# A change to a kernel

A Trainium2 kernel in Tile for eight cores. Each change is traced through the code before it is run; then its result is given, and at the end why.

## The inputs

From the reference program:

~~~python
D_MODEL = 1024
BATCH = 1
SEQ = 2048
DEPTH = 2
HEAD_DIM = 64
GRID_W = 64
NQ_A = 4
NKV_A = 2
NQ_B = 4
NKV_B = 2
NH_C = 4
NQ_D = 4
NKV_D = 2
DIFF_DIM = HEAD_DIM // 2
BRANCH_W = 4 * HEAD_DIM
D_MIX = 4 * BRANCH_W
D_IN = (2 * NQ_A + 2 * NKV_A) * HEAD_DIM + (2 * NQ_B + 2 * NKV_B) * HEAD_DIM + 4 * NH_C * HEAD_DIM + (2 * NQ_D + 2 * NKV_D) * 2 * DIFF_DIM
Q_BLOCK = 128
WINDOW = 128
NA_KH = 8
NA_KW = 16
ROPE_THETA = 10000.0
EPS = 1e-6
NEG_INF = -1e30
kernel_name = "hybrid_parallel_heads_encoder"
_drawn_inputs = setup_float32
def setup_float32(seed: int = 0) -> dict:
    key = jax.random.key(0)
    ks = jax.random.split(key, 14)
    f32 = jnp.float32
    nrm = lambda k, shp: jax.random.normal(k, shp, dtype=f32)
    return {
        "x": nrm(ks[0], (BATCH, SEQ, D_MODEL)),
        "norm_g": 1.0 + 0.02 * nrm(ks[1], (DEPTH, D_MODEL)),
        "w_in": nrm(ks[2], (DEPTH, D_MODEL, D_IN)) * D_MODEL ** -0.5,
        "w_out": nrm(ks[3], (DEPTH, D_MIX, D_MODEL)) * D_MIX ** -0.5,
        "qn_a": 1.0 + 0.02 * nrm(ks[4], (DEPTH, HEAD_DIM)),
        "kn_a": 1.0 + 0.02 * nrm(ks[5], (DEPTH, HEAD_DIM)),
        "sink_b": 0.5 * nrm(ks[6], (DEPTH, NQ_B)),
        "rpb_c": 0.1 * nrm(ks[7], (DEPTH, NH_C, 2 * NA_KH - 1, 2 * NA_KW - 1)),
        "lam_q1": 0.1 * nrm(ks[8], (DEPTH, DIFF_DIM)),
        "lam_k1": 0.1 * nrm(ks[9], (DEPTH, DIFF_DIM)),
        "lam_q2": 0.1 * nrm(ks[10], (DEPTH, DIFF_DIM)),
        "lam_k2": 0.1 * nrm(ks[11], (DEPTH, DIFF_DIM)),
        "subln_d": 1.0 + 0.02 * nrm(ks[12], (DEPTH, 2 * DIFF_DIM)),
        "final_g": 1.0 + 0.02 * nrm(ks[13], (D_MODEL,)),
    }
def setup_float32(seed=0):
    import zlib
    import numpy as np
    out = dict(_drawn_inputs(seed))
    spreads = {}
    factors = {'norm_g': 4.137,
     'qn_a': 8.0,
     'kn_a': 8.0,
     'sink_b': 8.0,
     'rpb_c': 8.0,
     'lam_k1': 4.473,
     'subln_d': 8.0,
     'final_g': 2.742}
    for name, (base, spread) in spreads.items():
        noise = np.random.default_rng([zlib.crc32(name.encode()), seed]).standard_normal(out[name].shape)
        drawn = base * np.exp(spread * noise) if base else spread * noise
        out[name] = __import__('jax').numpy.asarray(drawn.astype(out[name].dtype))
    for name, factor in factors.items():
        out[name] = (out[name] * factor).astype(out[name].dtype)
    return out
def setup_inputs():
    return {k: jnp.asarray(v).astype(jnp.bfloat16) for k, v in setup_float32(0).items()}
~~~

## The kernel

This version passes the check below. Parts that the changes do not touch are left out, as marked.

~~~python
import math
import numpy as np
import concourse.bass as bass
from concourse import mybir
AF = mybir.ActivationFunctionType
OP = mybir.AluOpType
AX = mybir.AxisListType
BF, F16, F32 = mybir.dt.bfloat16, mybir.dt.float16, mybir.dt.float32
S, D, HD = 2048, 1024, 64
EPS = 1e-6
RG = [list(range(8))]
MASKED = -1.0e30
GOFF, GLEN = 640, 1344
GROUPS = {
    "ka": (256, 256), "kd": (2816, 256), "kb": (1024, 256), "kc": (1792, 512),
    "qa": (0, 256), "qd": (2560, 256), "qb": (768, 256), "qc": (1536, 256),
    "ga": (512, 256), "gb": (1280, 256), "gc": (2304, 256), "gd": (3072, 256),
}
def input_shard_spec():
    return {"x": (None, ("core_a", "core_b", "hbm"), None)}
def _rope_tables():
    t = np.arange(S)
    f = np.float32
    def cs(pos, d):
        inv = np.power(f(10000.0), -np.arange(0, d, 2, dtype=f) / f(d)).astype(f)
        ang = pos.astype(f)[:, None] * inv[None, :]
        c, s = np.cos(ang).astype(f), np.sin(ang).astype(f)
        return np.concatenate([c, c], 1), np.concatenate([-s, s], 1)
# ... lines 29 to 50 left out
def kernel(tc, ins, outs):
    import ml_dtypes
    nc = tc.nc
    V, A, G, T = nc.vector, nc.scalar, nc.gpsimd, nc.tensor
# ... lines 55 to 60 left out
    gp = nc.dram_tensor("rpb_lin", [8, GLEN], BF)
    evb = nc.dram_tensor("evb", [8, 128, 2 * 768], F16)
    ET = mybir.EngineType
    LSTART = (20, 14)
    QROW = (0, 32, 96, 64)
    def bc(ap, shape):
        return ap.to_broadcast(shape)
# ... lines 68 to 71 left out
        tc.manual_schedule(engines={ET.SP}),
    ):
        NB = {"T": 2, "S": 1, "acc": 1, "M": 1}
        def bank(tag, shape, dtype=F32, name=None):
            return ps.tile(shape, dtype, name=name or tag, tag=tag, bufs=NB[tag])
        rr = [0]
        cycle = ["TSTM"]
        def anybank(shape, dtype, name):
            rr[0] += 1
            return bank(cycle[0][rr[0] % len(cycle[0])], shape, dtype, name)
        xb = {}
        x32 = {}
        for t in range(2):
            xb[t] = wk.tile([128, D], BF, name="xb", tag="h", bufs=3)
            nc.scalar.dma_start(out=xb[t][:], in_=ins["x"][0, t * 128:(t + 1) * 128, :])
        def load_gain(src):
            g_ = cst.tile([128, D], BF, name="gain", tag="gain")
            nc.sync.dma_start(out=g_[:], in_=src.partition_broadcast(128))
            return g_
# ... lines 91 to 94 left out
        def load_w(l, names):
            if "ka" in names:
                wall[:] = [cst.tile([128, 8 * 3328], BF, name="wall", tag="W"), 0]
            for g in names:
                o, n = GROUPS[g]
                w = wall[0][:, wall[1]:wall[1] + 8 * n].rearrange("p (k c) -> p k c", k=8)
                wall[1] += 8 * n
                loaded.append(nc.sync.dma_start(out=w, in_=ins["w_in"][l][:, o:o + n].rearrange("(k p) c -> p k c", p=128)))
                wtiles[g] = w
        def load_wo(l):
            w = cst.tile([128, 8, D], BF, name="wo", tag="wo")
            nc.sync.dma_start(out=w[:], in_=ins["w_out"][l].rearrange("(k p) c -> p k c", p=128))
            return w
        names = list(GROUPS)
        load_w(0, names[:2])
        rope = cst.tile([128, 2, 320], F32, name="rope")
        nc.sync.dma_start(out=rope[:], in_=rope_d[bass.ds(pid * 256, 256), :].rearrange("(t p) c -> p t c", p=128))
        def bload(name, n):
            t_ = cst.tile([128, n], BF, name=name + "_b")
            src = ins[name]
            src = src[:] if len(src.shape) == 1 else src.rearrange("l n -> (l n)")
            nc.sync.dma_start(out=t_[:], in_=src.partition_broadcast(128))
            return t_
        qn, kn = bload("qn_a", 128), bload("kn_a", 128)
        smalls = [bload(n, 64) for n in ("lam_q1", "lam_k1", "lam_q2", "lam_k2")], bload("subln_d", 128), bload("sink_b", 8)
        load_w(0, names[2:6])
        def late_loads(after):
            w0 = len(loaded)
            load_w(0, names[6:])
            for d in loaded[w0:]:
                tc.add_manual_dep(d.ins, after.ins.name, mybir.DependencyInfo(mybir.DependencyClass.Sync, mybir.DependencyReason.DATA), reason="exchange first")
            m = cst.tile([128, 2, 1152], BF, name="mask")
            nc.sync.dma_start(out=m[:], in_=mask_d[bass.ds(pid, 1)].rearrange("o p t c -> p (o t) c"))
            return m
        ident = cst.tile([128, 128], F16, name="ident")
        G.memset(ident[:], 0.0)
        G.affine_select(out=ident[:], in_=ident[:], pattern=[[-1, 128]], compare_op=OP.not_equal, fill=1.0, base=0, channel_multiplier=1)
        flip = cst.tile([128, 128], BF, name="flip")
        G.memset(flip[:], 0.0)
        G.affine_select(out=flip[:], in_=flip[:], pattern=[[1, 128]], compare_op=OP.not_equal, fill=1.0, base=-127, channel_multiplier=1)
        one1 = cst.tile([128, 1], F16, name="one1")
        G.memset(one1[:], 1.0)
        mhalf = cst.tile([128, 8], F32, name="mhalf")
        G.memset(mhalf[:], -0.5)
        def rsqrt(out, ss, n, width):
            t_ = wk.tile([128, 8], F32, name="rsq", tag="rsq", bufs=4)
            G.tensor_scalar(t_[:, 0:width], ss, 1.0 / n, EPS, op0=OP.mult, op1=OP.add)
            G.tensor_tensor(out, t_[:, 0:width], mhalf[:, 0:width], op=OP.pow)
        payall = cst.tile([128, 2, 644], F16, name="payall")
        paybll = cst.tile([128, 2, 768], F16, name="paybll")
        V.memset(payall[:], 1.0)
        ktok, QA, QD = {}, {}, {}
        for t in range(2):
            ktok[t] = cst.tile([128, 384], F16, name=f"ktok{t}")
# ... lines 149 to 151 left out
            QA[t] = cst.tile([128, 4, 128], F16, name=f"QA{t}")
            QD[t] = cst.tile([128, 2, 2, 128], F16, name=f"QD{t}")
            V.memset(QA[t][:], 0.0)
            V.memset(QD[t][:], 0.0)
        ev = cst.tile([128, 16, 644], F16, name="ev")
        at = {}
        def build_at(l):
            tab = cst.tile([128, 2, 4, 64], F32, name="atab", tag="atab")
            for i, (gain, sc) in enumerate(((qn, 0.125), (kn, 1.0))):
                g_ = gain[:, l * 64:(l + 1) * 64]
                V.scalar_tensor_tensor(tab[:, :, 2 * i, :], rope[:, :, 0:64], sc, bc(g_.unsqueeze(1), [128, 2, 64]), op0=OP.mult, op1=OP.mult)
                gv = g_.rearrange("p (u two h) -> p u two h", two=2, h=16)
                for t in range(2):
                    for hf in range(2):
                        V.scalar_tensor_tensor(
                            tab[:, t, 2 * i + 1, :].rearrange("p (u two h) -> p u two h", two=2, h=16)[:, :, hf, :],
                            rope[:, t, 64:128].rearrange("p (u two h) -> p u two h", two=2, h=16)[:, :, hf, :],
                            sc, gv[:, :, 1 - hf, :], op0=OP.mult, op1=OP.mult)
            at[l] = tab
        dq = cst.tile([128, 2, 64], F32, name="dq")
        nlam = cst.tile([128, 2], F32, name="nlam")
        gsub = {}
        sink = cst.tile([128, 8], F32, name="sink")
        def small_consts(lq1, lk1, lq2, lk2, subln, sinkb):
            V.tensor_scalar(dq[:], rope[:, :, 256:320], 32 ** -0.5, None, op0=OP.mult)
            lt = cst.tile([128, 2, 64], F32, name="lt")
            le = cst.tile([128, 2, 2], F32, name="le")
            V.tensor_mul(lt[:, 0, :], lq1[:], lk1[:])
            V.tensor_mul(lt[:, 1, :], lq2[:], lk2[:])
            V.reduce_sum(le[:], lt[:].rearrange("p i (l d) -> p i l d", l=2), axis=AX.X)
            A.activation(le[:], le[:], AF.Exp)
            V.tensor_sub(nlam[:], le[:, 1, :], le[:, 0, :])
            for l in range(2):
                li = 0.8 - 0.6 * math.exp(-0.3 * l)
                V.tensor_scalar(nlam[:, l:l + 1], nlam[:, l:l + 1], -li, None, op0=OP.add)
                gs = cst.tile([128, 64], F32, name=f"gsub{l}")
                V.tensor_scalar(gs[:], subln[:, l * 64:(l + 1) * 64], 0.5 * (1.0 - li), None, op0=OP.mult)
                gsub[l] = gs
            V.tensor_copy(sink[:], sinkb[:])
        def bias_table():
            zt = wk.tile([8, GLEN], BF, name="zt", tag="sm", bufs=3)
            G.memset(zt[:], 0.0)
            nc.sync.dma_start(out=gp[:], in_=zt[:])
            for l in range(2):
                dst = gp[l * 4:l * 4 + 4, GOFF - 464:GOFF - 464 + 960].rearrange("h (a b) -> h a b", b=64)[:, :, 1:32]
                nc.sync.dma_start(out=dst, in_=ins["rpb_c"][l])
        bias_tiles = {}
        def bias_steps(l):
            raws = []
            for t in range(2):
                bias_tiles[t] = cst.tile([128, 4, 768], BF, name=f"bias{t}", tag=f"bias{t}")
            def one(hd):
                raw = wk.tile([128, 896], BF, name="rawb", tag="sm", bufs=3)
                nc.sync.dma_start(out=raw[:], in_=bass.AP(gp, (l * 4 + hd) * GLEN + GOFF - 384 - 127, [[1, 128], [1, 896]]))
                raws.append(raw)
            def two(hd):
                for c in range(2):
                    fp = anybank([128, 448], F32, "flipb")
                    T.matmul(fp[:], lhsT=flip[:], rhs=raws[hd][:, c * 448:(c + 1) * 448], start=True, stop=True)
                    for t in range(2):
                        o = 128 * (1 - t)
                        lo, hi = max(o, c * 448), min(o + 768, (c + 1) * 448)
                        V.scalar_tensor_tensor(bias_tiles[t][:, hd, lo - o:hi - o], fp[:, lo - c * 448:hi - c * 448], 8.0,
                                               mask[:, t, 384 + lo - o:384 + hi - o], op0=OP.mult, op1=OP.add)
            one(0)
            for hd in range(4):
                if hd < 3:
                    one(hd + 1)
                yield
                two(hd)
                yield
        hT = {}
        gate = {}
        qs1, qs2 = {}, {}
        mix = {}
        def norm_rstd(x):
            junk = wk.tile([128, D], BF, name="junk", tag="mT", bufs=1)
            ss = wk.tile([128, 1], F32, name="ss", tag="ss")
            A.activation(junk[:], x, AF.Square, accum_out=ss[:])
            r = wk.tile([128, 1], F32, name="rstd", tag="rstd")
            rsqrt(r[:], ss[:], D, 1)
            return r
        def make_h(t, x, ng):
            r = norm_rstd(x)
            yield
            h = wk.tile([128, D], F16, name="h", tag="h", bufs=3)
            V.scalar_tensor_tensor(h[:], x, r[:], ng[:], op0=OP.mult, op1=OP.mult)
            pt = anybank([128, 8, 128], F16, "hTp")
            for k in range(8):
                T.transpose(pt[:, k, :], h[:, k * 128:(k + 1) * 128], ident[:])
            o = cst.tile([128, 8, 128], F16, name=f"hT{t}", tag=f"hT{t}")
            V.tensor_copy(o[:], pt[:])
            hT[t] = o
            yield
        def proj(t, g):
            n = GROUPS[g][1]
            p = anybank([128, n], F32, "z_" + g)
            for k in range(8):
                T.matmul(p[:], lhsT=hT[t][:, k, :], rhs=wtiles[g][:, k, :], start=(k == 0), stop=(k == 7))
            return p
        def rot(z, ctab, stab, units, half):
            w = units * 2 * half
            m = ctab.shape[1] // (2 * half)
            t1 = wk.tile([128, 256], F32, name="rt1", tag="rt1")
            t2 = wk.tile([128, 256], F32, name="rt2", tag="rt2")
# ... lines 257 to 261 left out
            for hf in range(2):
                if m == 1:
                    sv = bc(stab.rearrange("p (two h) -> p two h", two=2)[:, hf, :].unsqueeze(1), [128, units, half])
                    V.tensor_tensor(tv[:, :, hf, :], zv[:, :, 1 - hf, :], sv, op=OP.mult)
                else:
                    sv = bc(stab.rearrange("p (m two h) -> p m two h", two=2, h=half)[:, :, hf, :].unsqueeze(1), [128, nrep, m, half])
                    V.tensor_tensor(
# ... lines 269 to 271 left out
        def head_rs(z, nh):
            sq = wk.tile([128, 256], F32, name="sq", tag="th")
            A.activation(sq[:, 0:nh * 64], z, AF.Square)
            ss = wk.tile([128, 4], F32, name="hss", tag="hss")
            V.reduce_sum(ss[:, 0:nh], sq[:, 0:nh * 64].rearrange("p (h d) -> p h d", d=64), axis=AX.X)
            r = wk.tile([128, 4], F32, name="hrs", tag="hrs")
            rsqrt(r[:, 0:nh], ss[:, 0:nh], 64, nh)
            return r[:, 0:nh]
        def tp(dst, src, eng=None):
            p = anybank([128, len(src), 128], F16, "tp")
            for i, s_ in enumerate(src):
                T.transpose(p[:, i, :], s_, ident[:])
            return (eng or V.tensor_copy)(dst, p[:])
        def kv_steps(l, t):
            kt = ktok[t]
            z = proj(t, "ka")
            rs = head_rs(z[:, 0:128], 2)
            A.activation(payall[:, t, 384:514].rearrange("p (u c) -> p u c", c=65)[:, :, 0:64],
                         z[:, 128:256].rearrange("p (u c) -> p u c", c=64), AF.Copy, scale=0.5)
            a, b = rot(z[:, 0:128], at[l][:, t, 2, :], at[l][:, t, 3, :], 4, 16)
            V.tensor_add(a, a, b)
            for h in range(2):
                G.tensor_tensor(kt[:, h * 192:h * 192 + 64], a[:, h * 64:h * 64 + 64], bc(rs[:, h:h + 1], [128, 64]), op=OP.mult)
            yield
            z = proj(t, "kd")
            A.activation(payall[:, t, 514:644].rearrange("p (u c) -> p u c", c=65)[:, :, 0:64],
                         z[:, 128:256].rearrange("p (u c) -> p u c", c=64), AF.Copy)
            c, d = rot(z[:, 0:128], rope[:, t, 256:288], rope[:, t, 288:320], 4, 16)
            for u, dst in enumerate((128, 288, 96, 320)):
                V.tensor_add(kt[:, dst:dst + 32], c[:, u * 32:u * 32 + 32], d[:, u * 32:u * 32 + 32])
            yield
        def kv_tp(t):
            return tp(payall[:, t, 0:384].rearrange("p (a b) -> p a b", a=3), [ktok[t][:, i * 128:(i + 1) * 128] for i in range(3)])
        def kvb_steps(l, t):
            z = proj(t, "kb")
            A.activation(paybll[:, t, 128:256], z[:, 128:256], AF.Copy, scale=0.5)
            kb = wk.tile([128, 128], F16, name="kb16", tag="k16")
            a, b = rot(z[:, 0:128], rope[:, t, 128:192], rope[:, t, 192:256], 2, 32)
            V.tensor_add(kb[:], a, b)
            yield
            z = proj(t, "kc")
            A.activation(paybll[:, t, 512:768], z[:, 256:512], AF.Copy, scale=0.5)
            kc = wk.tile([128, 256], F16, name="kc16", tag="kc16")
            A.activation(kc[:], z[:, 0:256], AF.Copy)
            yield
            p = anybank([128, 3, 128], F16, "tp")
            for i, s_ in enumerate((kb[:], kc[:, 0:128], kc[:, 128:256])):
                T.transpose(p[:, i, :], s_, ident[:])
            V.tensor_copy(paybll[:, t, 0:128], p[:, 0, :])
            V.tensor_copy(paybll[:, t, 256:512], p[:, 1:3, :].rearrange("p a b -> p (a b)"))
            yield
        def q1_steps(l, t):
            z = proj(t, "qa")
            rs = head_rs(z[:], 4)
            a, b = rot(z[:], at[l][:, t, 0, :], at[l][:, t, 1, :], 8, 16)
            V.tensor_add(a, a, b)
            for kv in range(2):
                G.tensor_tensor(QA[t][:, 2 * kv:2 * kv + 2, kv * 64:kv * 64 + 64], a.rearrange("p (h d) -> p h d", d=64)[:, 2 * kv:2 * kv + 2, :],
                                bc(rs[:, 2 * kv:2 * kv + 2].unsqueeze(2), [128, 2, 64]), op=OP.mult)
            yield
            z = proj(t, "qd")
            a, b = rot(z[:], dq[:, t, 0:32], dq[:, t, 32:64], 8, 16)
            av, bv = (v.rearrange("p (kv g c x) -> p kv g c x", kv=2, g=2, c=2) for v in (a, b))
            for u in range(4):
                G.tensor_add(QD[t][:, :, u % 2, QROW[u]:QROW[u] + 32], av[:, u // 2, :, u % 2, :], bv[:, u // 2, :, u % 2, :])
            yield
            q1 = cst.tile([128, 8, 128], F16, name=f"qT{t}", tag=f"qT{t}")
            tp(q1[:], [QA[t][:, i, :] for i in range(4)] + [QD[t][:, i // 2, i % 2, :] for i in range(4)])
            qs1[t] = q1
            yield
        def q2_steps(l, t):
            z = proj(t, "qb")
            qb = wk.tile([128, 2, 2, 64], F16, name="qcb", tag="q16", bufs=2)
            a, b = rot(z[:], rope[:, t, 128:192], rope[:, t, 192:256], 4, 32)
            V.tensor_tensor(qb[:].rearrange("p g kv d -> p kv g d"), a.rearrange("p (kv g d) -> p kv g d", kv=2, g=2),
                            b.rearrange("p (kv g d) -> p kv g d", kv=2, g=2), op=OP.add)
            yield
            z = proj(t, "qc")
            qcc = wk.tile([128, 256], F16, name="qcc", tag="q16", bufs=2)
            A.activation(qcc[:], z[:], AF.Copy)
            yield
            q2 = cst.tile([128, 4, 128], F16, name=f"qT2{t}", tag=f"qT2{t}")
            tp(q2[:], [qb[:, 0].rearrange("p a b -> p (a b)"), qb[:, 1].rearrange("p a b -> p (a b)"), qcc[:, 0:128], qcc[:, 128:256]])
            qs2[t] = q2
            yield
        def g_steps(l, t):
            gt = cst.tile([128, 4, 256], F16, name=f"gate{t}", tag=f"gate{t}")
            for i, g in enumerate(("ga", "gb", "gc", "gd")):
                z = proj(t, g)
                th = wk.tile([128, 256], F32, name="th", tag="th")
                A.activation(th[:], z[:], AF.Tanh, scale=0.5)
                V.scalar_tensor_tensor(gt[:, i, :], th[:], 1.0, z[:], op0=OP.add, op1=OP.mult)
                if i == 3:
                    gv = gt[:, i, :].rearrange("p (h d) -> p h d", d=64)
                    G.tensor_tensor(gv, gv, bc(gsub[l][:].unsqueeze(1), [128, 4, 64]), op=OP.mult)
                    gate[t] = gt
                yield
        def gather(dst, src, stream):
            with tc.collective(replica_groups=RG, shared_outs=[dst], sems=1, stream=stream) as cc:
                (recv,) = cc.sems
                inc = cc.remote_dma_broadcast_einops(dst, src, remote_sem=recv, repeat="R p f -> S p R f")
                cc.wait_inc(recv, inc, acquire=[dst])
        win = [None]
        def windows():
            w = cst.tile([128, 6, 768], F16, name="win", tag="win")
            for i, r in enumerate((prev, pid, nxt)):
                nc.sync.dma_start(out=w[:, 2 * i:2 * i + 2, :], in_=evb[bass.ds(r, 1)].rearrange("o p (t f) -> p (o t) f", t=2))
            win[0] = w
        def local_steps(l, t, br):
            isb = br == "b"
            nb = 3 if isb else 6
            b0 = 1 + t if isb else 0
            nk = nb * 128
            wtile = win[0]
            q2 = qs2[t]
            bi = 1 if isb else 2
            for pr in range(2):
                heads = [j * 2 + pr if isb else pr * 2 + j for j in range(2)]
                hsl = slice(heads[0], heads[1] + 1, 2 if isb else 1)
                koff = 0 if isb else 256 + 128 * pr
                qi = pr if isb else 2 + pr
                mm = wk.tile([128, 2, 2], F32, name="lm", tag="lm")
                lsum = wk.tile([128, 2], F32, name="lsum", tag="lsum")
                sms = [wk.tile([128, 768], F32, name="sm", tag="sm", bufs=3) for _ in range(2)]
                for c in range(nb // 3):
                    sp = bank("S", [128, 2, 512], F32, "Sl")
                    for j in range(2):
                        rows = slice(j * 64, (j + 1) * 64)
                        T.matmul(sp[:, j, 0:384].rearrange("p (b c) -> p b c", c=128), lhsT=q2[rows, qi, :],
                                 rhs=wtile[rows, b0 + 3 * c:b0 + 3 * c + 3, koff:koff + 128], start=True, stop=True)
                    for j in range(2):
                        bt = mask[:, t, 0:384] if isb else bias_tiles[t][:, heads[j], c * 384:(c + 1) * 384]
                        V.tensor_tensor_reduce(out=sms[j][:, c * 384:(c + 1) * 384], in0=sp[:, j, 0:384], in1=bt, scale=0.125, scalar=-3.0e38,
                                               op0=OP.add, op1=OP.max, accum_out=mm[:, c, j:j + 1])
                    if c == 0:
                        yield
                nm = wk.tile([128, 2], F32, name="lnm", tag="lnm")
                if isb:
                    sk = sink[:, l * 4:l * 4 + 4][:, hsl]
                    V.tensor_tensor(mm[:, 0, :], mm[:, 0, :], sk, op=OP.max)
                    es = wk.tile([128, 2], F32, name="les", tag="les")
                    V.tensor_sub(es[:], sk, mm[:, 0, :])
                    A.activation(es[:], es[:], AF.Exp)
                else:
                    V.tensor_tensor(mm[:, 0, :], mm[:, 0, :], mm[:, 1, :], op=OP.max)
                V.tensor_scalar(nm[:], mm[:, 0, :], -1.0, None, op0=OP.mult)
                yield
                ps16 = []
                for j in range(2):
                    p16 = wk.tile([128, 768], F16, name="p16", tag="p16")
                    A.activation(p16[:, 0:nk], sms[j][:, 0:nk], AF.Exp, bias=nm[:, j:j + 1], accum_out=lsum[:, j:j + 1])
                    ps16.append(p16)
                    if not isb:
                        yield
                yield
                pt16 = []
                for j in range(2):
                    pp = bank("M", [128, 768], F16, "Tl")
                    for b in range(nb):
                        T.transpose(pp[:, b * 128:(b + 1) * 128], ps16[j][:, b * 128:(b + 1) * 128], ident[:])
                    pts = wk.tile([128, 768], F16, name="pts", tag="pts")
                    V.tensor_copy(pts[:, 0:nk], pp[:, 0:nk])
                    pt16.append(pts)
                    if not isb:
                        yield
                if isb:
                    V.tensor_add(lsum[:], lsum[:], es[:])
                rl = wk.tile([128, 2], F32, name="rl", tag="rl")
                V.reciprocal(rl[:], lsum[:])
                yield
                pv = bank("M", [128, 2, 64], F32, "pv")
                for j, head in enumerate(heads):
                    voff = 128 + j * 64 if isb else 512 + head * 64
                    for b in range(nb):
                        T.matmul(pv[:, j, :], lhsT=pt16[j][:, b * 128:(b + 1) * 128], rhs=wtile[:, b0 + b, voff:voff + 64],
                                 start=(b == 0), stop=(b == nb - 1))
                for j, head in enumerate(heads):
                    V.scalar_tensor_tensor(mix[t][:, bi, head * 64:(head + 1) * 64], pv[:, j, :], rl[:, j:j + 1],
                                           gate[t][:, bi, head * 64:(head + 1) * 64], op0=OP.mult, op1=OP.mult)
                yield
        UNITS = [(t, k) for t in range(2) for k in ("d0", "d1", "a")]
        def s_unit(t, kind, exact, emit):
            q1 = qs1[t]
            b = None if kind == "a" else int(kind[1])
            nj = 4 if exact else 1
            mx = wk.tile([128, 2, 2, 4], F32, name="mx", tag="mx")
            for j in range(nj):
                kts = slice(4 * j, 4 * j + 4) if exact else slice(1, 16, 4)
                for g in range(2):
                    sp = bank("S", [128, 2, 512])
                    for kv in range(2):
                        if b is None:
                            r, lh, ko = slice(kv * 64, kv * 64 + 64), 2 * kv + g, kv * 128
                        else:
                            u = 2 * kv + b
                            r, lh, ko = slice(QROW[u], QROW[u] + 32), 4 + 2 * g + b, (128, 256, 0, 256)[u]
                        T.matmul(sp[:, kv, :].rearrange("p (b c) -> p b c", c=128), lhsT=q1[r, lh, :], rhs=ev[r, kts, ko:ko + 128], start=True, stop=True)
                    V.reduce_max(mx[:, g, :, j], sp[:], axis=AX.X)
                    yield
            if b is None:
                for kv, o in enumerate((64, 32)):
                    V.tensor_reduce(QA[t][:, 2 * kv:2 * kv + 2, o], mx[:, :, kv, :], axis=AX.X, op=OP.max, negate=True)
                srcs = [QA[t][:, n, :] for n in range(4)]
            else:
                o, st = ((32, 32), (0, 96))[b]
                V.tensor_reduce(QD[t][:, :, b, o:o + st + 1:st], mx[:, :, :, 0:nj], axis=AX.X, op=OP.max, negate=True)
                srcs = [QD[t][:, g, b, :] for g in range(2)]
            def fin():
                qt = wk.tile([128, 4, 128], F16, name="qaug", tag="qaug", bufs=3)
                p = bank("M", [128, 4, 128], F16, "tpq")
                for n, s_ in enumerate(srcs):
                    T.transpose(p[:, n, :], s_, ident[:])
                V.tensor_copy(qt[:, 0:len(srcs)], p[:, 0:len(srcs)])
                return qt
            emit(fin)
        accs = {}
        flags = {}
        def post(l, t, kind, acc, eng, later, final):
            ac = wk.tile([128, 4, 65], F32, name="ac", tag="ac", bufs=3)
            V.tensor_copy(ac[:], acc[:])
            rl = wk.tile([128, 4], F32, name="rla", tag="rla", bufs=3)
            V.reciprocal(rl[:], ac[:, :, 64])
            gi = 0 if kind == "a" else 3
            mo = mix[t][:, gi, :].rearrange("p (h d) -> p h d", d=64)
            gg = gate[t][:, gi, :].rearrange("p (h d) -> p h d", d=64)
            def nb_(r):
                return bc(r[:].unsqueeze(2), [128, 4, 64])
# ... lines 499 to 502 left out
            elif kind == "d0":
                lm = wk.tile([128, 2], F32, name="lmx", tag="lmx")
# ... lines 505 to 508 left out
            else:
                o, lm = accs[t]
                V.reduce_max(lm[:, 1:2], ac[:, :, 64], axis=AX.X)
                V.tensor_scalar(rl[:], rl[:], nlam[:, l:l + 1], None, op0=OP.mult)
                V.tensor_reduce(lm[:, 0:1], lm[:], axis=AX.X, op=OP.max)
                big = wk.tile([128, 1], F16, name="big", tag="big")
                V.tensor_scalar(big[:], lm[:, 0:1], 1.0e30, None, op0=OP.is_gt)
                eng.tensor_tensor(ac[:, :, 0:64], ac[:, :, 0:64], nb_(rl), op=OP.mult)
                eng.tensor_add(o[:, :, 0:64], o[:, :, 0:64], ac[:, :, 0:64])
                eng.tensor_mul(ac[:, :, 0:64], o[:, :, 0:64], o[:, :, 0:64])
                ss = wk.tile([128, 4], F32, name="ssd", tag="ssd")
                rs = wk.tile([128, 4], F32, name="rsd", tag="rsd")
                def rest():
                    V.reduce_sum(ss[:], ac[:, :, 0:64], axis=AX.X)
                    rsqrt(rs[:], ss[:], 64, 4)
                    eng.tensor_mul(o[:, :, 0:64], o[:, :, 0:64], gg)
                    G.tensor_tensor(mo, o[:, :, 0:64], nb_(rs), op=OP.mult)
                    fp = bank("M", [1, 1], F32, "fp")
                    T.matmul(fp[:], lhsT=big[:], rhs=one1[:], start=True, stop=True)
                    fi = wk.tile([1, 1], mybir.dt.int32, name="fi", tag="fi")
                    V.tensor_copy(fi[:], fp[:])
                    flags[t] = fi
                    final()
                later(rest)
        def t_unit(t, kind, qt, lag, pend, fin):
            b = None if kind == "a" else int(kind[1])
            holder = []
            for s in range(8):
                tt = bank("T", [128, 2, 2, 2, 128])
                jobs = []
                for m in range(2):
                    kt = 2 * s + m
                    for kv in range(2):
                        if b is None:
                            T.matmul(tt[:, m, kv], lhsT=ev[:, kt, kv * 128:kv * 128 + 128], rhs=qt[:, 2 * kv:2 * kv + 2, :], start=True, stop=True)
                            jobs += [((m * 2 + kv) * 256 + g * 128, 2 * kv + g, kt, 384 + kv * 65) for g in range(2)]
                        else:
                            r = slice(kv * 64, kv * 64 + 64)
                            ko = 256 if b else (128, 0)[kv]
                            T.matmul(tt[:, kv, m], lhsT=ev[r, kt, ko:ko + 128], rhs=qt[r, 0:2, :], start=True, stop=True)
                            jobs += [((kv * 2 + m) * 256 + g * 128, 2 * kv + g, kt, 514 + kv * 65) for g in range(2)]
                p = wk.tile([128, 1024], F16 if b is None else BF, name="pT", tag="pT", bufs=lag + 2)
                A.activation(p[:], tt[:].rearrange("p n a b c -> p (n a b c)"), AF.Exp)
                def doav(p=p, jobs=jobs, s=s):
                    if s == 0:
                        holder.append(bank("acc", [128, 4, 65]))
                    for n, (off, ac, kt, vo) in enumerate(jobs):
                        T.matmul(holder[0][:, ac, :], lhsT=p[:, off:off + 128], rhs=ev[:, kt, vo:vo + 65],
                                 start=(s == 0 and n == 0), stop=(kt == 15), skip_group_check=True)
                pend.append(doav)
                if s == 7:
                    pend.append(lambda: fin(holder[0]))
                while len(pend) > lag:
                    pend.pop(0)()
                yield
        qaug = {}
        done_units = [0]
        avq = []
        LAG = 2
        tcur = [0]
        def s_stream():
            box = []
            def take():
                while len(qaug) >= tcur[0] + 3:
                    yield
                qaug[len(qaug)] = box.pop(0)()
            for i, (t, kind) in enumerate(UNITS):
                while t not in qs1:
                    yield
                for _ in s_unit(t, kind, kind == "a", box.append):
                    if box:
                        yield from take()
# ... lines 581 to 583 left out
        def t_stream(l):
            for i, (t, kind) in enumerate(UNITS):
                while i not in qaug:
                    yield
                tcur[0] = i
                last = i == len(UNITS) - 1
                def final():
                    done_units[0] += 1
                yield from t_unit(t, kind, qaug[i], LAG, avq,
                                  lambda acc, t=t, kind=kind, last=last: post(l, t, kind, acc, V if last else G, lambda f: avq.insert(2, f), final))
            while avq:
                avq.pop(0)()
                yield
        def fallback(l, t):
            fv = nc.values_load(flags[t][0:1, 0:1], engines=[ET.PE, ET.Activation, ET.DVE, ET.Pool], min_val=0, max_val=128)
            scr = wk.tile([128, 768], F32, name="fbs", tag="sm", bufs=3)
            p = wk.tile([128, 1024], BF, name="fbp", tag="mT", bufs=1)
            tt, sp, mp = bank("T", [128, 2, 2, 2, 128]), bank("S", [128, 2, 512]), bank("M", [128, 2, 128], F16)
            ac = [scr[:, n * 260:n * 260 + 260].rearrange("p (h x) -> p h x", x=65) for n in range(2)]
            qt = scr[:, 520:648].bitcast(F16).rearrange("p (g x) -> p g x", g=2)
            mx = scr[:, 648:664].rearrange("p (g kv j) -> p g kv j", g=2, kv=2)
            rl, ss, rs = (scr[:, 664 + 4 * n:668 + 4 * n] for n in range(3))
            q1 = qs1[t]
            acc = sp[:].rearrange("p n x -> p (n x)")[:, 0:260].rearrange("p (h x) -> p h x", x=65)
            o, w = ac[0][:, :, 0:64], ac[1][:, :, 0:64]
            mo = mix[t][:, 3, :].rearrange("p (h d) -> p h d", d=64)
            gg = gate[t][:, 3, :].rearrange("p (h d) -> p h d", d=64)
            def nb_(r):
                return bc(r.unsqueeze(2), [128, 4, 64])
            for b in range(2):
                with tc.If(fv != 0):
                    for j in range(4):
                        for g in range(2):
                            for kv in range(2):
                                u = 2 * kv + b
                                r, ko = slice(QROW[u], QROW[u] + 32), (128, 256, 0, 256)[u]
                                T.matmul(sp[:, kv, :].rearrange("p (b c) -> p b c", c=128), lhsT=q1[r, 4 + 2 * g + b, :],
                                         rhs=ev[r, 4 * j:4 * j + 4, ko:ko + 128], start=True, stop=True)
                            V.reduce_max(mx[:, g, :, j], sp[:], axis=AX.X)
                    c0, st = ((32, 32), (0, 96))[b]
                    V.tensor_reduce(QD[t][:, :, b, c0:c0 + st + 1:st], mx, axis=AX.X, op=OP.max, negate=True)
                    for g in range(2):
                        T.transpose(mp[:, g, :], QD[t][:, g, b, :], ident[:])
                    V.tensor_copy(qt, mp[:])
                    for s in range(8):
                        for m in range(2):
                            for kv in range(2):
                                r = slice(kv * 64, kv * 64 + 64)
                                ko = 256 if b else (128, 0)[kv]
                                T.matmul(tt[:, kv, m], lhsT=ev[r, 2 * s + m, ko:ko + 128], rhs=qt[r, :, :], start=True, stop=True)
                        A.activation(p[:], tt[:].rearrange("p n a b c -> p (n a b c)"), AF.Exp)
                        for n in range(8):
                            kv, m, g = n // 4, n // 2 % 2, n % 2
                            T.matmul(acc[:, 2 * kv + g, :], lhsT=p[:, n * 128:n * 128 + 128], rhs=ev[:, 2 * s + m, 514 + kv * 65:579 + kv * 65],
                                     start=(s == 0 and n == 0), stop=(s == 7 and m == 1), skip_group_check=True)
                    V.tensor_copy(ac[b], acc)
                    V.reciprocal(rl, ac[b][:, :, 64])
                    if b:
                        V.tensor_scalar(rl, rl, nlam[:, l:l + 1], None, op0=OP.mult)
                    V.tensor_tensor(ac[b][:, :, 0:64], ac[b][:, :, 0:64], nb_(rl), op=OP.mult)
                    if b:
                        V.tensor_add(o, o, w)
                        V.tensor_mul(w, o, o)
                        V.reduce_sum(ss, w, axis=AX.X)
                        G.tensor_scalar(rs, ss, 1.0 / 64, EPS, op0=OP.mult, op1=OP.add)
                        G.tensor_tensor(rs, rs, mhalf[:, 0:4], op=OP.pow)
                        V.tensor_mul(o, o, gg)
                        V.tensor_tensor(mo, o, nb_(rs), op=OP.mult)
        def out_steps(t, wo):
            mT = wk.tile([128, 8, 128], F16, name="mT", tag="mT", bufs=1)
            mf = mix[t][:].rearrange("p a b -> p (a b)")
            tp(mT[:], [mf[:, k * 128:(k + 1) * 128] for k in range(8)])
            yield
            for n in range(2):
                p = anybank([128, 512], F32, "op")
                for k in range(8):
                    T.matmul(p[:], lhsT=mT[:, k, :], rhs=wo[:, k, n * 512:(n + 1) * 512], start=(k == 0), stop=(k == 7))
                xs = x32[t][:, n * 512:(n + 1) * 512]
                V.tensor_add(xs, p[:], xs)
                yield
        og = [None]
        ov = outs[0][0].rearrange("(r t p) d -> t p r d", t=2, p=128)
        def final_steps(t, fg):
            r = norm_rstd(x32[t][:])
            yield
            if og[0] is None:
                og[0] = cst.tile([128, 2, 8, D], BF, name="og", tag="W")
            y = wk.tile([128, D], BF, name="y", tag="h", bufs=3)
            V.scalar_tensor_tensor(y[:], x32[t][:], r[:], fg[:], op0=OP.mult, op1=OP.mult)
            gather(og[0][:, t], y[:], "out")
            nc.sync.dma_start(out=ov[t], in_=og[0][:, t])
            yield
        def run(*gens):
            gens = list(gens)
            while gens:
                for g_ in list(gens):
                    if next(g_, "end") == "end":
                        gens.remove(g_)
        def chain(*gens):
            for g_ in gens:
                yield from g_
        def call(fn, *a):
            fn(*a)
            yield
        ev_ap = ev[:].rearrange("p (r t) f -> p r (t f)", t=2)
        evb_ap = evb[:].rearrange("r p f -> p r f")
        run(make_h(0, xb[0][:], ng), make_h(1, xb[1][:], ng))
        build_at(0)
        run(kv_steps(0, 0))
        for l in range(2):
            run(kv_steps(l, 1))
            if l == 0:
                kv_tp(0)
            done = kv_tp(1)
            gather(ev_ap, payall[:].rearrange("p t f -> p (t f)"), "kv")
            if l == 0:
                mask = late_loads(done)
                (lq1, lk1, lq2, lk2), subln, sinkb = smalls
                run(kvb_steps(l, 0))
            run(kvb_steps(l, 1))
            gather(evb_ap, paybll[:].rearrange("p t f -> p (t f)"), "local")
            if l == 0:
                small_consts(lq1, lk1, lq2, lk2, subln, sinkb)
                for t in range(2):
                    x32[t] = cst.tile([128, D], F32, name=f"x32{t}")
                    G.tensor_copy(x32[t][:], xb[t][:])
                bias_table()
                run(q1_steps(l, 0))
            for t in range(2):
                mix[t] = cst.tile([128, 4, 256], F16, name=f"mix{t}", tag=f"mix{t}")
            qaug.clear()
            tcur[0] = 0
            flags.clear()
            gate.clear()
            done_units[0] = 0
            cycle[0] = "SM"
            ss_, ts_ = s_stream(), t_stream(l)
            ldone = []
            bias_g = bias_steps(l)
            next(bias_g)
            windows()
            wo = load_wo(l)
            fillers = chain(*([q2_steps(l, 0)] if l == 0 else []), g_steps(l, 0), q1_steps(l, 1), q2_steps(l, 1), bias_g, g_steps(l, 1))
            local = chain(local_steps(l, 0, "b"), local_steps(l, 0, "c"), call(ldone.append, 0), local_steps(l, 1, "b"), local_steps(l, 1, "c"))
            state = {"s": True, "t": True, "l": True, "f": True}
            late = None
            rnd = 0
            fb = {0: None, 1: None}
            while state["s"] or state["t"] or state["l"] or state["f"]:
                if state["t"] and next(ts_, "end") == "end":
                    state["t"] = False
                if state["s"] and next(ss_, "end") == "end":
                    state["s"] = False
                if state["f"]:
                    if next(fillers, "end") == "end":
                        state["f"] = False
                        if l == 0:
                            load_w(1, names)
                            nxt_gain = load_gain(ins["norm_g"][1])
                        else:
                            nxt_gain = load_gain(ins["final_g"][:])
                if state["l"] and rnd >= LSTART[l]:
                    if next(local, "end") == "end":
                        state["l"] = False
                for t in range(2):
                    if fb[t] is None and t in flags:
                        fb[t] = rnd
                    if fb[t] is not None and fb[t] >= 0 and rnd >= fb[t] + 1:
                        fallback(l, t)
                        fb[t] = -1
                if late is None and done_units[0] >= 3 and ldone and fb[0] == -1:
                    qs1.pop(0)
                    qs2.pop(0)
                    if l == 0:
                        late = chain(out_steps(0, wo), make_h(0, x32[0][:], nxt_gain), call(build_at, 1), kv_steps(1, 0), call(kv_tp, 0), kvb_steps(1, 0), q1_steps(1, 0), q2_steps(1, 0))
                    else:
                        late = chain(out_steps(0, wo), final_steps(0, nxt_gain))
                if late:
                    next(late, "end")
                rnd += 1
            assert fb == {0: -1, 1: -1}
            run(late)
            cycle[0] = "TSTM"
            qs1.pop(1)
            qs2.pop(1)
            run(out_steps(1, wo))
            run(make_h(1, x32[1][:], nxt_gain) if l == 0 else final_steps(1, nxt_gain))
~~~

## The check

Each version is built for the chip and then run in the instruction-level simulator with its race detector on. The run must end, and the outputs must be finite and agree with the reference within bounds. A version can fail by a data race, a semaphore race, a deadlock, NaN or inf, wrong values, a read of memory that it has not written, or a refusal by the build. The simulator fills memory that was never written with NaN and refuses most reads of bytes that still belong to an earlier tile. Tile gives a tile its slot at its first write; tiles of one tag take their slots in the order in which the code first writes them, while other ready work may be reordered; a deadlock over slots is found when the kernel is built.

## Change 1, to the kernel above

~~~diff
--- before.py
+++ after.py
@@ -523,11 +523,14 @@
                     rsqrt(rs[:], ss[:], 64, 4)
                     eng.tensor_mul(o[:, :, 0:64], o[:, :, 0:64], gg)
                     G.tensor_tensor(mo, o[:, :, 0:64], nb_(rs), op=OP.mult)
-                    fp = bank("M", [1, 1], F32, "fp")
-                    T.matmul(fp[:], lhsT=big[:], rhs=one1[:], start=True, stop=True)
-                    fi = wk.tile([1, 1], mybir.dt.int32, name="fi", tag="fi")
-                    V.tensor_copy(fi[:], fp[:])
-                    flags[t] = fi
+                    flags[t] = big
+                    if t == 1:
+                        fp = bank("M", [1, 1], F32, "fp")
+                        for n in range(2):
+                            T.matmul(fp[:], lhsT=flags[n][:], rhs=one1[:], start=(n == 0), stop=(n == 1))
+                        fi = wk.tile([1, 1], mybir.dt.int32, name="fi", tag="fi")
+                        V.tensor_copy(fi[:], fp[:])
+                        flags["n"] = fi
                     final()
                 later(rest)
         def t_unit(t, kind, qt, lag, pend, fin):
@@ -594,11 +597,14 @@
             while avq:
                 avq.pop(0)()
                 yield
-        def fallback(l, t):
-            fv = nc.values_load(flags[t][0:1, 0:1], engines=[ET.PE, ET.Activation, ET.DVE, ET.Pool], min_val=0, max_val=128)
+        def fallback(l):
+            fv = nc.values_load(flags["n"][0:1, 0:1], engines=[ET.PE, ET.Activation, ET.DVE, ET.Pool], min_val=0, max_val=256)
             scr = wk.tile([128, 768], F32, name="fbs", tag="sm", bufs=3)
             p = wk.tile([128, 1024], BF, name="fbp", tag="mT", bufs=1)
             tt, sp, mp = bank("T", [128, 2, 2, 2, 128]), bank("S", [128, 2, 512]), bank("M", [128, 2, 128], F16)
+            for t in range(2):
+                exact_d(l, t, fv, scr, p, tt, sp, mp)
+        def exact_d(l, t, fv, scr, p, tt, sp, mp):
             ac = [scr[:, n * 260:n * 260 + 260].rearrange("p (h x) -> p h x", x=65) for n in range(2)]
             qt = scr[:, 520:648].bitcast(F16).rearrange("p (g x) -> p g x", g=2)
             mx = scr[:, 648:664].rearrange("p (g kv j) -> p g kv j", g=2, kv=2)
@@ -699,7 +705,7 @@
             if l == 0:
                 mask = late_loads(done)
                 (lq1, lk1, lq2, lk2), subln, sinkb = smalls
-                run(kvb_steps(l, 0))
+            run(kvb_steps(l, 0))
             run(kvb_steps(l, 1))
             gather(evb_ap, paybll[:].rearrange("p t f -> p (t f)"), "local")
             if l == 0:
@@ -708,7 +714,7 @@
                     x32[t] = cst.tile([128, D], F32, name=f"x32{t}")
                     G.tensor_copy(x32[t][:], xb[t][:])
                 bias_table()
-                run(q1_steps(l, 0))
+            run(q1_steps(l, 0))
             for t in range(2):
                 mix[t] = cst.tile([128, 4, 256], F16, name=f"mix{t}", tag=f"mix{t}")
             qaug.clear()
@@ -723,48 +729,37 @@
             next(bias_g)
             windows()
             wo = load_wo(l)
-            fillers = chain(*([q2_steps(l, 0)] if l == 0 else []), g_steps(l, 0), q1_steps(l, 1), q2_steps(l, 1), bias_g, g_steps(l, 1))
+            fillers = chain(q2_steps(l, 0), g_steps(l, 0), q1_steps(l, 1), q2_steps(l, 1), bias_g, g_steps(l, 1))
             local = chain(local_steps(l, 0, "b"), local_steps(l, 0, "c"), call(ldone.append, 0), local_steps(l, 1, "b"), local_steps(l, 1, "c"))
             state = {"s": True, "t": True, "l": True, "f": True}
-            late = None
             rnd = 0
-            fb = {0: None, 1: None}
             while state["s"] or state["t"] or state["l"] or state["f"]:
                 if state["t"] and next(ts_, "end") == "end":
                     state["t"] = False
                 if state["s"] and next(ss_, "end") == "end":
                     state["s"] = False
-                if state["f"]:
-                    if next(fillers, "end") == "end":
-                        state["f"] = False
-                        if l == 0:
-                            load_w(1, names)
-                            nxt_gain = load_gain(ins["norm_g"][1])
-                        else:
-                            nxt_gain = load_gain(ins["final_g"][:])
-                if state["l"] and rnd >= LSTART[l]:
-                    if next(local, "end") == "end":
-                        state["l"] = False
-                for t in range(2):
-                    if fb[t] is None and t in flags:
-                        fb[t] = rnd
-                    if fb[t] is not None and fb[t] >= 0 and rnd >= fb[t] + 1:
-                        fallback(l, t)
-                        fb[t] = -1
-                if late is None and done_units[0] >= 3 and ldone and fb[0] == -1:
-                    qs1.pop(0)
-                    qs2.pop(0)
+                if state["f"] and next(fillers, "end") == "end":
+                    state["f"] = False
                     if l == 0:
-                        late = chain(out_steps(0, wo), make_h(0, x32[0][:], nxt_gain), call(build_at, 1), kv_steps(1, 0), call(kv_tp, 0), kvb_steps(1, 0), q1_steps(1, 0), q2_steps(1, 0))
+                        load_w(1, names)
+                        nxt_gain = load_gain(ins["norm_g"][1])
                     else:
-                        late = chain(out_steps(0, wo), final_steps(0, nxt_gain))
-                if late:
-                    next(late, "end")
+                        nxt_gain = load_gain(ins["final_g"][:])
+                if state["l"] and rnd >= LSTART[l] and next(local, "end") == "end":
+                    state["l"] = False
                 rnd += 1
-            assert fb == {0: -1, 1: -1}
-            run(late)
+            fallback(l)
             cycle[0] = "TSTM"
-            qs1.pop(1)
-            qs2.pop(1)
-            run(out_steps(1, wo))
-            run(make_h(1, x32[1][:], nxt_gain) if l == 0 else final_steps(1, nxt_gain))
+            for t in range(2):
+                qs1.pop(t)
+                qs2.pop(t)
+            if l == 0:
+                run(out_steps(0, wo))
+                build_at(1)
+                run(make_h(0, x32[0][:], nxt_gain), out_steps(1, wo))
+                run(make_h(1, x32[1][:], nxt_gain), kv_steps(1, 0))
+                kv_tp(0)
+            else:
+                run(out_steps(0, wo))
+                run(final_steps(0, nxt_gain), out_steps(1, wo))
+                run(final_steps(1, nxt_gain))
~~~

### Trace

1. The hunks in order.
- `rest()` in `post`: `flags[t]` now holds the fp16 tile `big`. At t == 1 one `fp` in PSUM tag M receives two matmuls, and `fi` is stored as `flags["n"]`.
- `fallback(l)`: one `values_load` (max 256) and one set of `scr` (tag sm), `p` (tag mT), `tt`, `sp`, `mp`. `exact_d` runs for t = 0 and t = 1 on them.
- `kvb_steps(l, 0)` and `q1_steps(l, 0)` now run in both layers ahead of the loop.
- `fillers` now starts with `q2_steps(l, 0)` in both layers.
- The loop drops `late` and the per-t fallback. After it come `fallback(l)`, the pops, and the out/make_h/kv or final steps.

2. Keys of `flags`. UNITS is (0,d0),(0,d1),(0,a),(1,d0),(1,d1),(1,a). The d1 unit of t = 0 is index 1 and that of t = 1 is index 4, so its `rest` runs later in the code. `flags.clear()` precedes both, per layer. When `for n in range(2)` runs, `flags[0]` and `flags[1]` both exist. `rest` is put in with `avq.insert(2, f)`; `t_stream` ends only after `while avq`, and the loop runs until `state["t"]` is false. So `flags["n"]` exists at `fallback(l)`.

3. Lifetime of `big`. The t = 0 tile was formerly read within its own `rest`; now it is read three units later, after the t = 1 tile is written. Can the shared tag "big" lock up? The default `bufs` of `wk` lies in an omitted line. With two slots both tiles fit. With one slot, the write of the second `big` waits for the n = 0 matmul. That matmul reads only the first `big` and needs the M slot for `fp`. The n = 1 matmul then follows. No cycle forms with either count.

4. The two matmuls. Both write `fp[:]`, a [1,1] fp32, n = 0 with start and n = 1 with stop. Nothing is placed between them in tag M, which has one slot. By the Trainium skill's PSUM page, a first matmul clears the bits and overwrites, and the next adds where the bit is set; the result is the count over both tiles, from 0 to 256, matching `max_val=256`. The operands are fp16 from SBUF with 128 contraction rows, and DVE evacuates PSUM into int32 SBUF. All are legal.

5. `exact_d` reads. It needs `qs1[t]`, `QD[t]`, `ev`, `gate[t]` and `mix[t]` of layer l. The pops of `qs1` come after `fallback(l)`. The query values in QD[0] are next rewritten by `q1_steps(1, 0)`, at the top of layer 1; those in QD[1] were last filled by this layer's `q1_steps(l, 1)`. `ev` is overwritten by the next layer's gather, which is later. `gate.clear()` is also later. Each value still belongs to layer l.

6. Sharing `scr`, `p` and the banks across t. For t = 0, b = 0: `mx` is filled for j 0..3 and g 0..1, `qt` is copied, and `ac[0]` is filled. b = 1 fills `ac[1]` and combines into `mo`. For t = 1 the same regions are written anew before being read (`reduce_max` into `mx`, `tensor_copy(qt, ...)`, `tensor_copy(ac[b], acc)`). Tile tracks the overwrites. If only one t is flagged, the other is recomputed exactly as well, which gives the same quantity. `fv` is one register value used by four Ifs and nothing rewrites it.

7. Fillers at l = 1. `q2_steps(1, 0)` takes rounds 0–2, `g_steps(1, 0)` 3–6, `q1_steps(1, 1)` 7–9, `q2_steps(1, 1)` 10–12. `bias_g` has seven yields left after `next(bias_g)`, so 13–19; `g_steps(1, 1)` takes 20–23. Local work starts at `LSTART[1]` = 14. Is the bias late for "c"? Branch b yields five times per pr, ten in all (14–23), so "c" starts at 24, after the last `two(3)`. `qs2[0]` exists by round 2. `gate[1]` is set at 23 and local b of t = 1 begins past 40.

8. `post` of unit 0 reads `gate[0]`. The T unit needs eight rounds after `qaug[0]`, and its `fin` stays in `avq` past them. Round 6 for `gate[0]` precedes it. For `post` of unit 3, `gate[1]` is set by round 23, while three 8-round units come before it.

9. Layer 1's K side. At the end of layer 0: `out_steps(0)`, `build_at(1)`, `make_h(0)` beside `out_steps(1)`, then `make_h(1)` beside `kv_steps(1, 0)`, then `kv_tp(0)`. `kv_steps(1, 0)` reads `hT[0]`, `at[1]` and `wtiles["ka"]`; all three are written earlier, the weights by `load_w(1, names)` at the end of the fillers. Every layer 0 projection has been issued by then, so the old W slot can be freed. Layer 1 then runs `kv_steps(1, 1)` and `kv_tp(1)`; both halves of `payall` are filled before the gather. `paybll` gets t = 0 and t = 1 before the "local" gather. `q1_steps(1, 0)` supplies `qs1[0]` before `s_stream` runs.

10. Tag mT has one slot: `fbp`, mT of t = 0, `junk`, mT of t = 1, `junk`. In `run(make_h(0, ...), out_steps(1, wo))` `junk` is written and never read, then mT is written and consumed. No tile waits on a later one of the tag. PSUM tags and SBUF tags are unchanged in size.

11. SP is in program order. The W and gain loads wait for earlier reads: `ng` by the initial `make_h` pair, layer 1's gain by both `make_h` calls that precede `load_gain(ins["final_g"][:])`. `load_wo(1)` follows both `out_steps` of layer 0.

12. The end of layer 1. `out_steps(0)` precedes `final_steps(0)`, and `out_steps(1)` precedes `final_steps(1)`. `og` takes tag W after the last `proj`. The "out" gathers keep the order t = 0, then t = 1, each followed by its store. `x32[t]` is complete before each norm.

13. Weighing. No fault was met. The riskiest new access is the late read of `flags[0]`, closed by the n = 0 matmul needing nothing from the second `big`. Next is `exact_d` for t = 0 after the loop, closed by the pops and `q1_steps(1, 0)` coming later. The residual risk is in omitted pool settings. The forecast is that the version passes.

Verdict before the run: it passes the check (chance of passing: 91 in 100).

### Result

The version deadlocked.

~~~text
concourse.bass_interp.DeadlockException: Deadlock detected!
Tile og_5319 (needed by I-5323, InstRemoteDMABroadcastHostgenTriggerAnt from kernel.py::370) is waiting for a slot of tag 'W' of pool 'const' (bufs=1); all of that tag's slots are held by wall_1311.
Tile S_3566 (needed by I-3567, InstMatmult from kernel.py::468) is waiting for a slot of tag 'S' (without tag= or offset=, a tile's tag is its name) of pool 'ps' (bufs=1); all of that tag's slots are held by Sl_3546.
Tile sm_3545 (needed by I-3550, InstCustomDveAnt from kernel.py::404) is waiting for a slot of tag 'sm' (without tag= or offset=, a tile's tag is its name) of pool 'work' (bufs=3); all of that tag's slots are held by rawb_3087, rawb_3540, sm_3544.
If the tiles on a line above must be live at the same time, raise bufs= for their tag or give some of them another tag.
Core 0, ins I-3568, InstMatmult from kernel.py::468 deadlocked waiting for instruction I-3567, InstMatmult from kernel.py::468 to start in instruction I-3568
Core 0, ins I-3569, InstTensorReduce from kernel.py::469 deadlocked waiting for instruction I-3568, InstMatmult from kernel.py::468 to complete in instruction I-3569
Core 0, ins I-3569, InstTensorReduce from kernel.py::469 deadlocked waiting for instruction I-3567, InstMatmult from kernel.py::468 to complete in instruction I-3569
Core 0, ins I-3575, InstMatmult from kernel.py::210 deadlocked waiting for instruction I-3567, InstMatmult from kernel.py::468 to start in instruction I-3575
Core 0, ins I-3576, InstTensorScalarPtr from kernel.py::214 deadlocked waiting for instruction I-3575, InstMatmult from kernel.py::210 to complete in instruction I-3576
Core 0, ins I-3576, InstTensorScalarPtr from kernel.py::214 deadlocked waiting for instruction I-3567, InstMatmult from kernel.py::468 to start in instruction I-3576
[cut]
~~~

## Trying a fix

The S line has `S_3566` waiting for `Sl_3546`; the sm line has `sm_3545`, needed by I-3550, facing `rawb_3087`, `rawb_3540` and `sm_3544`. I-3575, the flip matmul that frees `rawb_3087`, waits behind I-3567 in the order of tag `"S"`. I-3550 must read `Sl_3546` first, so the ring closes. The message is cut afterwards.
At l = 1 the added `q2_steps(1, 0)` moves `bias_g` from round 10 to 13. `next(bias_g)` already made two raws, so round 13 runs `two(0)`, round 14 `one(2)` and round 15 `two(1)`. Local work starts in round 14: two raws plus two `sms` need four of three slots. The og line follows from the stall.
Local work must start after `two(2)`, now round 17. Moving `LSTART[1]` restores that spacing and keeps the new chain.

~~~diff
--- before.py
+++ after.py
@@ -62,5 +62,5 @@
     evb = nc.dram_tensor("evb", [8, 128, 2 * 768], F16)
     ET = mybir.EngineType
-    LSTART = (20, 14)
+    LSTART = (20, 17)
     QROW = (0, 32, 96, 64)
     def bc(ap, shape):
~~~

At round 17 `two(2)` precedes local work, leaving one unread raw and two `sms`: three slots. The next pair comes at round 22, after `two(3)` at 19. Layer 0 still starts at 20, past its last raw. No tile grows. The remaining risk is a fault hidden behind this one in the moved tail: the shared fallback tiles, the late `big`, or a race in the last gathers. None shows in the printed lines. Chance of passing: 87 in 100.

The patched version passed the check.

The run confirms that the later start breaks the cycle; nothing was run on a chip. The patch cures the fault, keeps the change whole, and gives up the three rounds in which local work was coded earlier. "Local work must start after `two(2)`" is too strong: a start in round 15, after `two(1)`, also finds one unread raw and two `sms`. `one(3)` in round 16 would then wait for `two(2)` or the `Exp` reads, none of which needs it. That start was not run. A separate tag for the raws is another place to mend, and it would take more SBUF.

## Why change 1 failed

The deciding rule is in the message and in the check: a tag's tiles take their slots in the order in which the code first writes them, so a waiting tile is safe only where the last reader of some held slot does not stand behind it. Before the change, bias ran in rounds 10–16, and `two(2)` was coded in round 14 ahead of local work. Head 3's `raw` and two `sm` tiles then filled the tag exactly.

On a chip. The build stops while the instructions are being ordered, so no program exists and nothing reaches a chip.

The trace in hindsight. Step 7 had the deciding numbers: bias "13–19" and "Local work starts at `LSTART[1]` = 14". Of the bias it asked only whether its values were ready for "c". It did not list what `one(2)` and the first `sms` hold together in round 14, although both `wk.tile` lines print `tag="sm", bufs=3`, nor that `Sl` and `flipb` can both take the `"S"` bank.

Step 10 examined only tag mT and dismissed the rest with "PSUM tags and SBUF tags are unchanged in size". Sizes were unchanged, but the order of first writes was not. Step 13 put the remaining risk in omitted pool settings, though the `sm` and S counts were printed.

The round counts in step 7, "c" at 24 included, recount correctly. The patched version passed with only the start round moved, so the run showed no second fault.

To carry over. When a change lengthens one interleaved generator against a fixed start round such as `LSTART`, list the live tiles of every tag the generators share from that round on, in code order. Where they exceed the slots, check that the last reader of at least one held slot does not stand behind the waiting tile, directly or through another tag.
